# A change to a kernel

A Trainium2 kernel in raw Bass. Each change is traced through the code before it is run; then its result is given, and at the end why.

## The inputs

From the reference program:

~~~python
D_MODEL = 1024
BATCH = 1
SEQ = 512
DEPTH = 1
CHUNK = 64
EPS = 1e-6
RWKV_HEAD = 64
RWKV_HEADS = 8
RWKV_WIDTH = RWKV_HEADS * RWKV_HEAD
DECAY_LORA = 64
ICLR_LORA = 64
GATE_LORA = 128
GN_EPS = 64e-5
MLSTM_HEADS = 4
MLSTM_DK = 64
MLSTM_DV = 128
MLSTM_QK = MLSTM_HEADS * MLSTM_DK
MLSTM_WIDTH = MLSTM_HEADS * MLSTM_DV
CONV_WIDTH = 4
GATE_SOFTCAP = 15.0
MIX_WIDTH = RWKV_WIDTH + MLSTM_WIDTH
RWKV_COLS = 3 * RWKV_WIDTH + DECAY_LORA + ICLR_LORA + GATE_LORA
MLSTM_COLS = 2 * MLSTM_QK + 2 * MLSTM_WIDTH + 2 * MLSTM_HEADS
IN_COLS = RWKV_COLS + MLSTM_COLS
N_GROUPS = 4
EXPERTS_PER_GROUP = 8
N_EXPERTS = N_GROUPS * EXPERTS_PER_GROUP
TOP_K = 2
D_EXPERT = 256
D_CONV = D_MODEL
CONV_WIDTH_2 = 31
SSM_EXPAND = 2
D_INNER = SSM_EXPAND * D_MODEL
HEAD_DIM = 64
N_SSM_HEADS = D_INNER // HEAD_DIM
D_STATE = 128
SSM_CONV_WIDTH = 4
D_XBC = D_INNER + 2 * N_GROUPS * D_STATE
D_FF = ((8 * D_MODEL // 3 + 255) // 256) * 256
NORM_EPS = 1e-6
LN_EPS = 1e-5
def setup_inputs(seed=0):
    out = dict(first_inputs(seed))
    for name, value in second_inputs(seed + 1).items():
        if name != "x":
            out[name + "_2"] = value
    return out
def setup_inputs(seed=0):
    import zlib
    import numpy as np
    out = dict(_drawn_inputs(seed))
    spreads = {}
    factors = {'ada_b': 4.462,
     'mix_norm_w': 7.935,
     'rwkv_w_up': 22.04,
     'rwkv_k_k': 200.0,
     'rwkv_k_a': 4.494,
     'rwkv_gn_w': 64.0,
     'rwkv_gn_b': 200.0,
     'mlstm_conv_b': 200.0,
     'mlstm_i_b': 64.0,
     'mlstm_hn_w': 64.0,
     'ffn_norm_w': 31.816,
     'moe_b_group': 64.0,
     'moe_b_router': 64.0,
     'b_ada_mix_2': 5.571,
     'conv_dw_b_2': 8.0,
     'conv_ln_w_2': 3.976,
     'conv_ln_b_2': 35.732,
     'ssm_conv_b_2': 8.0,
     'd_skip_2': 8.0,
     'ssm_norm_w_2': 3.068,
     'b_ada_ffn_2': 4.781,
     'rwkv_w0': 8.0,
     'mlstm_conv_w': 8.0,
     'mlstm_f_b': 8.0}
    for name, (base, spread) in spreads.items():
        noise = np.random.default_rng([zlib.crc32(name.encode()), seed]).standard_normal(out[name].shape)
        drawn = base * np.exp(spread * noise) if base else spread * noise
        out[name] = __import__('jax').numpy.asarray(drawn.astype(out[name].dtype))
    for name, factor in factors.items():
        out[name] = (out[name] * factor).astype(out[name].dtype)
    return out
~~~

## The kernel

This version passes the check below. Parts that the changes do not touch are left out, as marked.

~~~python
from contextlib import ExitStack
import numpy as np
import concourse.bass as bass
from concourse import mybir
ALU = mybir.AluOpType
ACT = mybir.ActivationFunctionType
F32 = mybir.dt.float32
F32R = mybir.dt.float32r
AX = mybir.AxisListType
P = 128
T = 512
D = 1024
LN_EXP = "natural_log_exp_and_others"
KD = D // P
TT = T // P
RING = 6
MORE = 18
UNIT = 8 * P
PAD = 4
TP = T + PAD
RW = 4
R_TILES = 14
M_TILES = 12
# ... lines 24 to 27 left out
NE = 32
PAIRS = NE // 2
PAIR_UNITS = 12
MOE_FIRST = 34
# ... lines 32 to 35 left out
EG = 8
# ... lines 37 to 39 left out
COLUMNS = [
# ... lines 41 to 44 left out
    ("mlstm_conv_w", 16), ("mlstm_conv_b", 4), ("mlstm_hn_w", 4), ("mlstm_i_b", 1),
# ... lines 46 to 52 stand in the diff
    COL[_name] = NCOL
# ... lines 54 to 59 left out
CON, NCON = {}, 0
for _name, _n in CONSTS:
    CON[_name] = NCON
# ... lines 63 to 68 left out
MODS = 96
MOD_EARLY = 16
MOD_ARENA = 32
MOD_LATE = 40
MOD_OUT = 64
MOD_RING = 4
FIRST = 6
SH_M, SC_M, G_M, SH_F, SC_F, G_F = (8 * i for i in range(6))
# ... lines 77 to 106 stand in the diff
    "ln_var_done": ("kk_sum_done", 4),
# ... lines 108 to 119 left out
    "group_mean": ("r_a", 4),
# ... lines 121 to 131 stand in the diff
    "ln_square": ("gate_r", 4),
# ... lines 133 to 232 left out
        self.engine, self.semaphore, self.count = engine, semaphore, 0
# ... lines 234 to 238 left out
def two_block_program(nc, x_d, w_d, mod_w_d, c_d, col_d, con_d, sma_d, lora_d, combine_d, h_d, y_d, x_kept_d, out_d):
    with ExitStack() as ctx:
        signals = {}
        def S(name):
            while name in GOES_ON:
                name = GOES_ON[name][0]
            if name not in signals:
                signals[name] = ctx.enter_context(nc.semaphore(name))
            return signals[name]
        def at_count(name, n):
            semaphore = S(name)
            while name in GOES_ON:
                name, before = GOES_ON[name]
                n = n + before
            return semaphore, n
        base = {}
        def sb(name, shape):
            base[name] = -(-nc.sbuf_base // 32) * 32
            return ctx.enter_context(nc.sbuf_tensor(name, shape, F32))
        def halves(name, over, offset, *shape):
            return nc.alloc_sbuf_tensor_at(name, [P, *shape], F32R, offset=base[over] + 4 * offset)
        ring = sb("ring", [P, RING, UNIT])
        xT = sb("xT", [P, KD, T])
        hT = sb("hT", [P, KD, T])
        col = sb("col", [P, NCOL])
        con = sb("con", [P, NCON])
        sma = sb("sma", [P, NSMA])
        mod = sb("mod", [P, 96])
        late = sb("late", [P, 3, D])
# ... lines 268 to 273 left out
        AW = 29920
        arena = sb("arena", [P, AW])
        bank = [ctx.enter_context(nc.psum_tensor(f"bank{b}", [P, T], F32)) for b in range(8)]
        def area(offset, *shape):
            n = int(np.prod(shape))
            assert offset + n <= AW, (offset, n)
            v = arena[:, offset:offset + n]
            if len(shape) == 2:
                v = v.rearrange("p (a b) -> p a b", a=shape[0])
            if len(shape) == 3:
                v = v.rearrange("p (a b c) -> p a b c", a=shape[0], b=shape[1])
            return v
# ... lines 286 to 289 left out
        def row_to_all(row, rows, lo=0):
            i = CON["ident"] + row
            return con[lo:lo + rows, i:i + 1].broadcast_to([rows, P])
        def row_to_half(row, rows):
            i = CON["ident"] + row
            return con[0:rows, i:i + 1].broadcast_to([rows, 64])
        ident, ones, head_ones = constant("ident"), constant("ones"), constant("head_ones")
        gates_w = sma[:, SMA["gates"]:SMA["gates"] + 64].rearrange("p (k n) -> p k n", k=8)
# ... lines 298 to 305 stand in the diff
        hi_ring_2 = halves("hi_ring_2", "arena", AW - 2 * UNIT, 2, UNIT)
# ... lines 307 to 329 left out
        first_w = area(6192, FIRST, UNIT)
# ... lines 331 to 336 stand in the diff
        gates_lo_r = halves("gates_lo", "sma", SMA["gates"], 8, 8)
        gates_hi_r = ctx.enter_context(nc.sbuf_tensor("gates_hi", [P, 8, 8], F32R))
        ring_r = halves("lo_ring", "ring", 0, RING, UNIT)
        hT_r = halves("h_lo", "hT", 0, KD, T)
# ... lines 341 to 343 left out
        m_proj = area(0, M_TILES, TP)
# ... lines 345 to 359 left out
        def x_in(t, lo=0, n=T):
            return r_proj[:, t, PAD + lo:PAD + lo + n]
        at = {}
# ... lines 363 to 369 left out
        def m_rows(row, lo=0, n=T):
# ... lines 371 to 446 left out
        def pe_head_sums(pe, mm, take):
            for h in range(MH):
                out = take(("m_sum", h), ("m_std", h + 1))
                pe.wait_ge(*at_count("m_square", h + 1))
                mm(out[:, :], ones, m_square[:, h, :]).then_inc(S("m_sum_done"), 1)
        def act_mlstm_gates(act, steps):
            act.wait_ge(*at_count("gate_bias", 2))
# ... lines 454 to 461 left out
            act.activation(m_rows(f_row), m_rows(f_row), ACT.Ln, bias=column("one", rows=MH)).then_inc(S("forget"), 1)
        def act_q_k(act):
# ... lines 464 to 469 stand in the diff
                act.activation(v_tok[:, tt, :], bank[at[("v_tok", tt)]][:, :], ACT.Copy).then_inc(S("v_tok"), 1)
# ... lines 471 to 617 left out
        u_tok = area(0, TT, 512)
# ... lines 619 to 625 stand in the diff
        prod = ring_words[:, 8 * 512:8 * 768].rearrange("p (q n) -> p q n", q=8)
# ... lines 627 to 630 left out
        def chains(k):
            first = 4 * (k // 2) + k % 2
# ... lines 633 to 639 left out
        def of_chains(x, k, lo=0, hi=256):
            first, last = chains(k)
            return x[:, first:last + 1:last - first, lo:hi]
        def by_chain(x):
# ... lines 644 to 650 stand in the diff
                mm(out[:, :], lora_up[0:64, n * P:n * P + P], r_proj[0:64, WA_TILE, PAD:TP]).then_inc(S("lora_done"), 1)
# ... lines 652 to 664 stand in the diff
                mm(out[:, :], head_ones, bonus[:, n, :]).then_inc(S("bonus_done"), 1)
            r_f, k_f, v_f = r_proj[:, 0:4, PAD:TP], r_proj[:, 4:8, PAD:TP], r_proj[:, 8:12, PAD:TP]
            def turn(i, src, tt):
# ... lines 668 to 673 left out
            def pairs(kind, tt, rhs):
                out = [take((kind, 2 * tt + par), ("pairs", (0 if kind == "ab" else 8) + 2 * tt + par + 1)) for par in range(2)]
                for j in range(4):
                    for i, lhs in enumerate((b_in, k_f)):
                        for c in range(2):
                            tok = slice(tt * P + 64 * c, tt * P + 64 * c + 64)
                            into = chunk_half(1 - c if kind == "ab" and i == 0 else c)
                            for par in range(2):
                                rows = slice(64 * par, 64 * par + 64)
# ... lines 683 to 699 left out
            def level_zero(k):
                for x, q in enumerate(chains(k)):
                    pe.wait_ge(*at_count("level", n_level(0, k, x)))
                turned = take(("turned", 0, k), ("inv", n_level(0, k, 0)))
# ... lines 704 to 725 left out
            def right(l, k):
                pe.wait_ge(*at_count("inv", n_level(l - 1, k, 1)))
                if l < 5:
                    turned = take(("turned", l, k), ("inv", n_level(l, k, 0)))
# ... lines 730 to 748 left out
            def beside(s):
# ... lines 750 to 753 left out
# ... lines 754 to 759 stand in the diff
# ... lines 760 to 762 left out
            for k in range(4):
# ... lines 764 to 766 left out
                def one(x, q, rows, half, c, i):
# ... lines 768 to 771 left out
            for two in range(2):
                out = [take(("w_t", two, c), ("w_t", 2 * two + c + 1)) for c in range(2)]
                for a in range(2):
                    for i in range(4):
                        for par in range(2):
                            q, h = 4 * two + 2 * a + par, 2 * i + par
                            for c in range(2):
                                rows = slice(64 * c, 64 * c + 64)
# ... lines 780 to 784 left out
            def keys_values(c):
                tt, rows = c // 2, slice(64 * (c % 2), 64 * (c % 2) + 64)
# ... lines 787 to 851 left out
        def act_rwkv(act, steps, upper_out):
# ... lines 853 to 858 stand in the diff
            act.wait_ge(*at_count("y_mlstm", MH))
# ... lines 860 to 865 stand in the diff
            act.preload_act_table_set(LN_EXP)
# ... lines 867 to 878 stand in the diff
                act.activation(cum_inv[:, n, :], sums[:, n, :], ACT.Exp, scale=DECAY).then_inc(S("cum"), 1)
                act.activation(cum_p[:, n, :], sums[:, n, :], ACT.Exp, scale=-DECAY).then_inc(S("cum"), 1)
# ... lines 881 to 886 stand in the diff
            act.wait_ge(*at_count("r_ready", RW))
            def turned(i, tt):
                act.wait_ge(*at_count("r_turned", 4 * i + tt + 1))
                act.activation((v_tok_r, kk_tok, b_tok, k_tok_r)[i][:, tt, :], bank[at[("r_tok", i, tt)]][:, :], ACT.Copy).then_inc(S("r_tok"), 1)
            def product(l, k):
# ... lines 892 to 894 left out
# ... lines 895 to 902 stand in the diff
                    act.activation(ab[:, q, 256:512], bank[at[("bv", q)]][:, 0:256], ACT.Copy).then_inc(S("bv"), 1)
            product(1, 0)
            for s in range(20):
# ... lines 906 to 911 left out
# ... lines 912 to 918 stand in the diff
                                   four(bank[at[("u", q)]][:, 0:256]), ACT.Copy).then_inc(S("u"), 1)
            for two in range(2):
                for c in range(2):
                    act.wait_ge(*at_count("w_done", 2 * two + c + 1))
                    into = w_t[:, :, two * 256:two * 256 + 256].rearrange("p n (a c t) -> p n a c t", a=2, c=2)[:, :, :, c, :]
                    act.activation(into, bank[at[("w_t", two, c)]][:, :].rearrange("p (a n t) -> p n a t", a=2, n=4), ACT.Copy).then_inc(S("w_t"), 1)
# ... lines 925 to 929 left out
            def rate_out(tt):
                act.wait_ge(*at_count("gn_var_done", tt + 1))
                if tt:
                    act.wait_ge(*at_count("gn_scaled", tt))
# ... lines 934 to 973 left out
        def dve_rwkv(dve, steps, modulate, mod_bias, half_add):
# ... lines 975 to 1014 left out
            def masked(kind, q, into, mask):
# ... lines 1016 to 1018 left out
                if kind == "ab":
                    m = constant(mask, 0, 64).rearrange("p (a t) -> p a t", a=1).broadcast_to([P, 8, 64])
                    dve.tensor_tensor(into[0].rearrange("p (h t) -> p h t", h=8), bank[at[(kind, q)]][:, :].rearrange("p (h t) -> p h t", h=8), m, ALU.mult).then_inc(S("pairs"), 1)
                else:
                    dve.tensor_tensor(four(into[0]), out[:, 0, :, :], m, ALU.mult)
                    dve.tensor_tensor(four(into[1]), out[:, 1, :, :], m, ALU.mult).then_inc(S("pairs"), 1)
# ... lines 1025 to 1034 left out
            for k in range(4):
                for part, (name, lo) in enumerate((("turned", 256), ("plain", 0))):
# ... lines 1037 to 1043 stand in the diff
                for part, (name, lo) in enumerate((("turned", 256), ("plain", 0))):
# ... lines 1045 to 1047 left out
                    x = of_chains(inv2, k, lo, lo + 256)
                    dve.tensor_tensor(x, x, by_chain(bank[at[(name, l, k)]][:, :]), ALU.subtract).then_inc(S("inv"), 1)
# ... lines 1050 to 1058 stand in the diff
                    y = y_rwkv[:, n, tt * P:tt * P + P]
                    last = dve.scalar_tensor_tensor(y, y, column("rwkv_gn_w", n), gn_rate[:, n, :], ALU.mult, ALU.mult)
                last.then_inc(S("gn_scaled"), 1)
# ... lines 1062 to 1067 left out
            for c in range(2 * TT):
                tt, half = divmod(c, 2)
                rows = slice(64 * half, 64 * half + 64)
# ... lines 1071 to 1102 left out
            dve.tensor_tensor(y, y, gate_r[:, :, tt * P:tt * P + P], ALU.mult).then_inc(S("y_last"), 1)
            dve.wait_ge(*at_count("y_hi", MH + TT))
            dve.tensor_tensor(y_rwkv_r[:, :, tt * P:tt * P + P], y, y_hi_r[:, 0:RW, tt * P:tt * P + P].bitcast(F32), ALU.subtract).then_inc(S("y_last"), 1)
# ... lines 1106 to 1145 left out
        first, second = area(7656, TT, EG), area(7696, TT, EG)
# ... lines 1147 to 1163 left out
        flag_f = area(9920, 1)
# ... lines 1165 to 1182 stand in the diff
            return 12 * p + 16 if p < PAIRS - 1 else 12 * p + 8
# ... lines 1184 to 1186 left out
        def pe_moe(pe, mm, flip, take, unit, freed):
# ... lines 1188 to 1213 left out
            for n in range(2 * TT):
                for i in range(2):
                    half = slice(CAP_E * i, CAP_E * i + CAP_E)
                    last = mm(out[half, 0:2 * PAIRS].rearrange("p (v e) -> p v e", v=2), slot_of[:, n, :],
                              slot_value[:, :, n, i:NE:2], n == 0, n == 2 * TT - 1)
            last.then_inc(S("slots_done"), 1)
# ... lines 1220 to 1227 stand in the diff
            pe.wait_ge(*at_count("flag", 1))
# ... lines 1229 to 1496 left out
            def rows_out(p, par):
                for i in range(2):
                    act.wait_ge(*at_count("rows_turned", p * 2 + (i + 1)))
                    for n in range(4):
                        k = 4 * i + n
                        last = act.activation(rows_t[:, par, k * P:k * P + P], bank[i][:, n * P:n * P + P], ACT.Identity,
                                              bias=mod[:, SH_F + k:SH_F + k + 1], scale=gain[:, k:k + 1])
                    last.then_inc(S("expert_in"), 1)
# ... lines 1505 to 2128 left out
            dve.tensor_tensor(row_dtw[0:NE, :], row_tmp[0:NE, :], row_dt[0:NE, :], ALU.mult).then_inc(S("rows"), 1)
# ... lines 2130 to 2363 left out
        def pool_split(pool, first, count, before, homes=2):
# ... lines 2365 to 2368 left out
                pool.tensor_tensor(hi, w, column("zero").broadcast_to([P, UNIT]), ALU.add).then_inc(S("split_hi"), 1)
# ... lines 2370 to 2380 left out
            pool.tensor_tensor(gates_hi_r[:, :, :], gates_w, column("zero").rearrange("p (a b) -> p a b", a=1).broadcast_to([P, KD, 8]), ALU.add).then_inc(S("gates_hi"), 1)
# ... lines 2382 to 2390 left out
            def mm(out, lhsT, rhs, start=True, stop=True):
                return pe.matmul(out, lhsT, rhs, start=start, stop=stop, skip_group_check=True)
            def flip(out, x):
                return pe.matmul(out, x, ident, start=True, stop=True, is_transpose=True, skip_group_check=True)
            rotation = [8]
            def take(key, freed_by, b=None):
                if b is None:
                    b = turn[0] % rotation[0]
                    turn[0] = (b + 1) % rotation[0]
                if freed[b] is not None:
                    pe.wait_ge(*at_count(*freed[b]))
                freed[b] = freed_by
                at[key] = b
                return bank[b]
# ... lines 2405 to 2571 left out
        def _(sp):
            def load_mod(i):
                if i < MOD_ARENA:
                    slot, into = i % MOD_RING, mod_ring[:, i % MOD_RING, :]
                    if i >= MOD_RING:
                        sp.wait_ge(*at_count("mod_used", i - MOD_RING + 1))
# ... lines 2578 to 2590 stand in the diff
                    sp.wait_ge(*at_count("unit_done", u - RING + 1))
                into = first_w[:, u, :] if u < FIRST else ring[:, u % RING, :]
                sp.dma_start(into, w_d[u]).then_inc(S(f"landed{u % RING}"), 16)
            x_flat = xT[:, :, :].rearrange("p a b -> p (a b)")
            sp.dma_start(silu_c, c_d[0:1, :].broadcast_to([P, D])).then_inc(S("c_landed"), 16)
# ... lines 2596 to 2598 left out
            for u in range(FIRST):
                load_unit(u)
                if u == 2:
                    sp.dma_start(col[:, :], col_d).then_inc(S("columns_landed"), 16)
# ... lines 2603 to 2606 left out
            sp.dma_start(con[:, :], con_d).then_inc(S("consts_landed"), 16)
            sp.dma_start(sma[:, :], sma_d).then_inc(S("smalls_landed"), 16)
            sp.dma_start(late[:, 1, :], lora_d).then_inc(S("smalls_landed"), 16)
            for i in range(MOD_EARLY, MOD_EARLY + MOD_RING):
                load_mod(i)
            in_units = M_TILES + R_TILES
            for i in range(MOD_EARLY + MOD_RING, MOD_ARENA):
                if i % 2 == 0:
                    load_unit(2 * RING + (i - MOD_EARLY - MOD_RING) // 2)
                load_mod(i)
            for u in range(3 * RING, in_units):
                load_unit(u)
                if u == 3 * RING:
# ... lines 2620 to 2631 stand in the diff
                load_unit(u)
            sp.dma_start(x_flat, x_d).then_inc(S("x_landed"), 16)
# ... lines 2634 to 2668 stand in the diff
                sp.wait_ge(*at_count(f"h_stored{par}", 16 * TT // 2))
# ... lines 2670 to 2674 left out
            def load_late(u):
                sp.wait_ge(*at_count("unit_done", u - RING + 1))
                sp.dma_start(ring[:, u % RING, :], w_d[u]).then_inc(S(f"landed{u % RING}"), 16)
# ... lines 2678 to 2683 left out
            for u in range(start, start + RING):
                sp.wait_ge(*at_count("unit_done", MOE_FIRST + ups_before(PAIRS - 3) + 2 + u - start + 1))
                sp.dma_start(ring[:, u % RING, :], w_d[u]).then_inc(S(f"landed{u % RING}"), 16)
# ... lines 2687 to 2721 left out
        def _(act):
# ... lines 2723 to 2736 left out
            in_units = M_TILES + R_TILES
# ... lines 2738 to 2747 left out
            def r_tile(t):
# ... lines 2749 to 2751 left out
                act.activation(x_in(t), bank[at[("r", t)]][:, :], ACT.Copy).then_inc(S("r_proj"), 1)
# ... lines 2753 to 2768 left out
            for t in range(11, R_TILES):
# ... lines 2770 to 2776 stand in the diff
                if k in (2, 4):
# ... lines 2778 to 2803 left out
        def _(dve):
            steps = Steps(dve, S("vector_step"))
            def modulate(lo, hi):
                for i in range(lo, hi):
                    if i < MOD_ARENA:
# ... lines 2809 to 2826 stand in the diff
                both = slice(SH_M + k, SC_M + k + 1, SC_M - SH_M)
                bias = slice(COL["ada_b"] + SH_M + k, COL["ada_b"] + SC_M + k + 1, SC_M - SH_M)
                steps.mark(dve.tensor_tensor(mod[:, both], mod[:, both], col[:, bias], ALU.add))
# ... lines 2830 to 2838 left out
            for k in range(KD):
                steps.wait()
                dve.scalar_tensor_tensor(hT[:, k, :], xT[:, k, :], gain[:, k:k + 1], rstd[:, 1, :], ALU.mult, ALU.mult).then_inc(S("norm_mix_scaled"), 1)
# ... lines 2842 to 2848 left out
                dve.tensor_scalar(m_small[0:MH, i:i + 1], column(name, rows=MH), 1 / CAP, None, ALU.mult).then_inc(S("gate_bias"), 1)
# ... lines 2850 to 2916 left out
        def _(pool):
            pool.memset(m_proj[:, :, 0:PAD], 0.0).then_inc(S("pads"), 1)
            pool.memset(early_ones, 1.0).then_inc(S("ones"), 1)
            pool_lower(pool, FIRST, M_TILES + R_TILES - FIRST, FIRST)
            def lower_out(j):
                u = OUT_FIRST + j
                pool.wait_ge(*at_count("split_hi", u + 1))
                pool.tensor_tensor(ring_r[:, u % RING, :], ring[:, u % RING, :], hi_unit(u).bitcast(F32), ALU.subtract).then_inc(S("split"), 1)
# ... lines 2925 to 2929 left out
            pool.tensor_tensor(dt_hi_r[:, :, :], dt_w, column("zero").rearrange("p (a b) -> p a b", a=1).broadcast_to([P, KD, 32]), ALU.add).then_inc(S("dt_hi"), 1)
            pool.wait_ge(*at_count("dt_hi", 1))
# ... lines 2932 to 2938 stand in the diff
# ... lines 2939 to 2941 left out
    t = w.reshape(kt, P, n // P, P).transpose(2, 1, 0, 3)
# ... lines 2943 to 2945 left out
def weight_stream(a):
    w_in, w2 = a["w_in"][0], a["w_in_2"][0]
    parts = [_units(w_in, slice(1792, 1792 + 1536)), _units(w_in, slice(0, 1792))]
    w_out = a["w_out"][0]
    halves = _units(np.concatenate([w_out[512:], w_out[:512]])).reshape(4, 2, P, 2, 512)
    parts += [halves.transpose(3, 0, 2, 1, 4).reshape(KD, P, UNIT)]
    down = a["moe_w_down"][0].reshape(NE, 2, P, D)
# ... lines 2953 to 2960 stand in the diff
                  for i in range(2) for h in range(2)]
        parts += [_units(w2, slice(z0 + 512 * g, z0 + 512 * g + 512)),
                  _units(w2, slice(x0 + 2048 + 128 * g, x0 + 2048 + 128 * g + 128)),
                  _units(w2, slice(x0 + 2560 + 128 * g, x0 + 2560 + 128 * g + 128)),
# ... lines 2965 to 2973 left out
    for n in range(F_TILES):
        parts += [f_in[n:n + 1], f_in[F_TILES + n:F_TILES + n + 1]]
    parts += [_units(a["w_ffn_down_2"][0])]
# ... lines 2977 to 2983 stand in the diff
        v = v.reshape(-1, P).T
        out[:, COL[name]:COL[name] + v.shape[1]] = v
    for name, _ in COLUMNS:
        if name == "d_skip_2":
            put(name, np.repeat(a[name][0], 64))
        elif name in ("mlstm_i_b", "mlstm_f_b"):
            out[:4, COL[name]] = a[name][0]
        elif name in ("dt_bias_2", "a_log_2"):
# ... lines 2992 to 3029 left out
    rows = lambda w: w.reshape(KD, P, -1).transpose(1, 0, 2).reshape(P, -1)
# ... lines 3031 to 3063 left out
~~~

## The check

Each version is built for the chip and then run in the instruction-level simulator with its race detector on. The run must end, and the outputs must be finite and agree with the reference within bounds. A version can fail by a data race, a semaphore race, a deadlock, NaN or inf, wrong values, a read of memory that it has not written, or a refusal by the build. The simulator fills memory that was never written with NaN and refuses most reads of bytes that still belong to an earlier tile. The race detector takes semaphore waits and drains, with what follows from them, as order. Queue order serves between TensorE's matmuls and transposes, except in the row-tile case below; on another engine it does not order a compute instruction's write after an earlier compute instruction's read, whatever the distance. It also counts as data races, when nothing orders them, two engines on one PSUM bank and 32-partition quadrant, reads included; two matmuls from different row tiles of one tiling mode into one bank and quadrant; and two Pool instructions in which different Q7 cores both read or both write the same 16 partitions, the cores being counted from each operand's start partition. A wait on an engine's compute instruction covers its earlier compute instructions. Most reads of SBUF or PSUM bytes last written under another tensor's name are refused, padding included.

## Change 1, to the kernel above

~~~diff
--- before.py
+++ after.py
@@ -46,7 +46,7 @@
     ("mlstm_f_b", 1), ("conv_dw_w_2", TAPS * 8), ("conv_dw_b_2", 8), ("conv_ln_w_2", 8),
     ("conv_ln_b_2", 8), ("ssm_conv_w_2", 4 * 24), ("ssm_conv_b_2", 24), ("ssm_norm_w_2", 16),
     ("d_skip_2", 16), ("dt_bias_2", 1), ("a_log_2", 1),
-    ("eps_norm", 1), ("eps_gn", 1), ("eps_ln", 1), ("one", 1), ("zero", 1), ("kk_floor", 1), ("kk_floor_off", 1), ("eps_square", 1),
+    ("eps_norm", 1), ("eps_gn", 1), ("eps_ln", 1), ("one", 1), ("zero", 1), ("kk_floor", 1), ("kk_floor_off", 1), ("eps_square", 1), ("c", 8), ("c_2", 8),
 ]
 COL, NCOL = {}, 0
 for _name, _n in COLUMNS:
@@ -77,30 +77,33 @@
 SH_2, SC_2, G_2, SH_3, SC_3, G_3 = (48 + 8 * i for i in range(6))
 GOES_ON = {
     "moe_w0": ("v_turned", 4),
-    "dt_done": ("moe_w0", 192),
+    "dt_done": ("moe_w0", 96),
     "moe_w1": ("gate_cols_done", 1),
-    "b_turned": ("moe_w1", 192),
+    "b_turned": ("moe_w1", 96),
     "moe_w2": ("max_done", 4),
-    "ssm_cols_done": ("moe_w2", 192),
+    "ssm_cols_done": ("moe_w2", 96),
     "moe_w3": ("inter_done", 4),
-    "cb_done": ("moe_w3", 192),
+    "cb_done": ("moe_w3", 96),
     "moe_w4": ("k_turned", 2),
-    "x_turned": ("moe_w4", 160),
-    "moe_w5": ("qk_done", 4),
-    "states_done": ("moe_w5", 160),
+    "x_turned": ("moe_w4", 80),
+    "mod_turned": ("qk_done", 4),
+    "moe_w5": ("mod_turned", 2),
+    "states_done": ("moe_w5", 80),
     "moe_w6": ("exp_m_done", 4),
-    "acs_done": ("moe_w6", 160),
-    "moe_w7": ("num_done", 4),
-    "pair_acs_done": ("moe_w7", 160),
+    "acs_done": ("moe_w6", 80),
+    "mod_cols": ("num_done", 4),
+    "moe_w7": ("mod_cols", 2),
+    "pair_acs_done": ("moe_w7", 80),
     "moe_w8": ("den_done", 4),
-    "y_off_done": ("moe_w8", 160),
+    "y_off_done": ("moe_w8", 80),
     "moe_w9": ("m_state_done", 3),
-    "y_diag_done": ("moe_w9", 160),
-    "moe_w10": ("m_sum_done", 4),
-    "group_sum_done": ("moe_w10", 160),
+    "y_diag_done": ("moe_w9", 80),
+    "mod_rows_out": ("m_sum_done", 4),
+    "moe_w10": ("mod_rows_out", 6),
+    "group_sum_done": ("moe_w10", 80),
     "moe_w11": ("lora_done", 12),
     "moe_w12": ("c_landed", 16),
-    "moe_w13": ("c_2_landed", 16),
+    "moe_w13": ("x_landed_b", 16),
     "moe_w14": ("bonus_out", 4),
     "moe_w15": ("y_rwkv", 3),
     "ln_mean_done": ("moe_w11", 160),
@@ -121,11 +124,12 @@
     "group_gain": ("m_state", 3),
     "ln_log": ("smalls_landed", 32),
     "later": ("x_landed", 32),
-    "c_2_landed": ("x_landed_b", 16),
     "mod_landed_a": ("pads", 2),
     "mod_landed_b": ("gates_done", 2),
-    "gn_scaled": ("gate_bias", 2),
-    "y_last": ("m_proj", 12),
+    "silu_col": ("gate_bias", 2),
+    "gn_scaled": ("silu_col", 1),
+    "mod_rows": ("m_proj", 12),
+    "y_last": ("mod_rows", 6),
     "bonus_b": ("r_proj", 14),
     "c_3_landed": ("columns_landed", 16),
     "mod_landed_out": ("consts_landed", 16),
@@ -298,8 +302,10 @@
         router_w = sma[:, SMA["router"]:SMA["router"] + 288].rearrange("p (k n) -> p k n", k=8)
         dt_w = sma[:, SMA["dt"]:SMA["dt"] + 256].rearrange("p (k n) -> p k n", k=8)
         silu_c = late[:, 0, :]
-        LATE_SLOTS = [(0, late[:, 1, :], 128), (1, late[:, 2, :], 256), ("_a", arena[:, 0:D], 0), ("_b", arena[:, D:2 * D], 0)]
-        OUT_SLOTS = [(0, late[:, 1, :], 224), (1, late[:, 2, :], 352), ("_out", arena[:, 8192:8192 + D], 0)]
+        OUT_SLOTS = [(0, late[:, 1, :], 256), (1, late[:, 2, :], 384), ("_out", arena[:, 8192:8192 + D], 0)]
+        ROW_LANDED = [(0, 128), (1, 256), ("_a", 0), ("_b", 0)]
+        ROW_FIRST = 2
+        silu_col = sb("silu_col", [P, 2 * KD])
         lora_up, g_up = late[:, 1, 0:512], late[:, 1, 512:D]
         router_b = sma[:, SMA["router_b"]:SMA["router_b"] + 36]
         hi_ring_1 = [halves("hi_ring_1a", "arena", 23656, UNIT), halves("hi_ring_1b", "arena", 27752, UNIT)]
@@ -331,6 +337,8 @@
         first_lo_r = halves("first_lo", "arena", 6192, FIRST, UNIT)
         first_hi_r = halves("first_hi", "arena", 13416, FIRST, UNIT)
         early_ones = area(6192 + FIRST * UNIT, P)
+        def n_used(i):
+            return i if i <= MOD_LATE else i - (MOD_OUT - MOD_LATE)
         def mod_column(i):
             return i if i >= MOD_EARLY else (SC_M if i % 2 == 0 else SH_M) + i // 2
         in_h_hi_r = halves("in_h_hi", "xT", 0, KD, T)
@@ -464,6 +472,7 @@
             for t in range(4):
                 act.wait_ge(*at_count("m_conv", 16 + t - 3))
                 act.activation(q_k[:, t, :], q_k[:, t, :], ACT.Silu, bias=column("mlstm_conv_b", t)).then_inc(S("q_k"), 1)
+            act.activation(silu_col[:, :], col[:, COL["c"]:COL["c"] + 2 * KD], ACT.Silu).then_inc(S("silu_col"), 1)
         def act_v_tok(act):
             for tt in range(TT):
                 act.wait_ge(*at_count("v_turned", tt + 1))
@@ -619,7 +628,6 @@
         r_b, r_k = area(25704, 2 * TT, 256), area(27752, 2 * TT, 256)
         level_t = area(4128, 2 * TT, 256)
         gn_square, gn_rate = area(4128, RW, P), area(4640, RW, P)
-        silu_c2 = area(12384, D)
         ab = xT
         ring_words = ring[:, :, :].rearrange("p a b -> p (a b)")
         inv2 = ring_words[:, 0:8 * 512].rearrange("p (q n) -> p q n", q=8)
@@ -644,7 +652,28 @@
             return x.rearrange("p (x n) -> p x n", x=2)
         def four(x):
             return x.rearrange("p (h t) -> p h t", h=4)
+        def mod_rows_in(b):
+            return late[:, 2, b % 4 * P:b % 4 * P + P] if b < 4 else late[:, 2, 512 + b % 4 * P:512 + b % 4 * P + P]
         def pe_rwkv(pe, mm, flip, take, out_half):
+            def mod_rows(b):
+                slot, before = ROW_LANDED[b % 4]
+                out = take(("mod_rows", b), ("mod_rows_out", b + 1))
+                pe.wait_ge(*at_count("silu_col", 1))
+                pe.wait_ge(*at_count(f"mod_landed{slot}", before + 64 * (b // 4 + 1)))
+                for k in range(KD):
+                    for j in range(4):
+                        n = 4 * b + j
+                        c = (KD if MOD_LATE + n >= 48 else 0) + k
+                        last = mm(out[32 * j:32 * j + 32, 0:P], silu_col[:, c:c + 1].broadcast_to([P, 32]),
+                                  ring[:, (ROW_FIRST + n) % RING, k * P:k * P + P], k == 0, k == KD - 1)
+                last.then_inc(S("mod_rows"), 1)
+            def mod_columns(b, count):
+                out = take(("mod_cols", b), ("mod_cols", b // 4 + 1))
+                pe.wait_ge(*at_count("mod_rows_out", b + count))
+                for i in range(count):
+                    last = flip(out[:, i * P:i * P + P], mod_rows_in(b + i))
+                last.then_inc(S("mod_turned"), 1)
+            mod_rows(0)
             pe.wait_ge(*at_count("r_lora", 2))
             for n in range(RW):
                 out = take(("decay_up", n), ("rate", n + 1))
@@ -652,13 +681,18 @@
             for n in range(RW):
                 out = take(("a_up", n), ("r_a", n + 1))
                 mm(out[:, :], lora_up[64:128, n * P:n * P + P], r_proj[64:128, WA_TILE, PAD:TP]).then_inc(S("lora_done"), 1)
+            mod_rows(1)
             for n in range(RW):
                 out = take(("kk_sum", n), ("kk_floor", n + 1))
                 pe.wait_ge(*at_count("kk_square", n + 1))
                 mm(out[:, :], head_ones, kk_square[:, n, :]).then_inc(S("kk_sum_done"), 1)
+            mod_rows(2)
             for n in range(RW):
                 out = take(("g_up", n), ("gate_r", n + 1))
                 mm(out[:, :], g_up[:, n * P:n * P + P], r_proj[:, G_TILE, PAD:TP]).then_inc(S("lora_done"), 1)
+            mod_rows(3)
+            mod_rows(4)
+            mod_rows(5)
             for n in range(RW):
                 out = take(("bonus_sum", n), ("bonus_out", n + 1))
                 pe.wait_ge(*at_count("bonus_in", n + 1))
@@ -754,6 +788,8 @@
                 elif s >= 8:
                     i = (s - 8) // 4
                     turn(i + 1, (kk, b_in, k_f)[i], s % 4)
+            mod_columns(0, 4)
+            mod_columns(4, 2)
             left(1, 0)
             for s in range(20):
                 if s < 19:
@@ -853,6 +889,10 @@
             act.wait_ge(*at_count("shifted", R_TILES))
             act.activation(r_proj[0:64, WA_TILE, PAD:TP], r_proj[0:64, WA_TILE, PAD:TP], ACT.Tanh).then_inc(S("r_lora"), 1)
             act.activation(x_in(G_TILE), x_in(G_TILE), ACT.Sigmoid).then_inc(S("r_lora"), 1)
+            def rows_out(b):
+                act.wait_ge(*at_count("mod_rows", b + 1))
+                act.wait_ge(*at_count("mod_used", MOD_LATE))
+                act.activation(mod_rows_in(b), bank[at[("mod_rows", b)]][:, 0:P], ACT.Copy).then_inc(S("mod_rows_out"), 1)
             for n in range(RW):
                 act.wait_ge(*at_count("kk_raw", n + 1))
                 act.activation(kk_square[:, n, :], kk[:, n, :], ACT.Square).then_inc(S("kk_square"), 1)
@@ -860,6 +900,7 @@
             for n in range(RW):
                 act.wait_ge(*at_count("lora_done", n + 1))
                 act.activation(rate[:, n, :], bank[at[("decay_up", n)]][:, :], ACT.Sigmoid, bias=column("rwkv_w0", n)).then_inc(S("rate"), 1)
+            rows_out(0)
             for n in range(RW):
                 act.wait_ge(*at_count("lora_done", RW + n + 1))
                 act.activation(b_in[:, n, :], bank[at[("a_up", n)]][:, :], ACT.Sigmoid, bias=column("rwkv_a0", n)).then_inc(S("r_a"), 1)
@@ -867,12 +908,14 @@
             for n in range(RW):
                 act.wait_ge(*at_count("kk_sum_done", n + 1))
                 act.activation(kk_gain[:, n, :], bank[at[("kk_sum", n)]][:, :], ACT.Relu, bias=column("kk_floor_off")).then_inc(S("kk_floor"), 1)
+            rows_out(1)
             act.wait_ge(*at_count("kk_floor", RW))
             for n in range(RW):
                 steps.mark(act.activation(kk_gain[:, n, :], kk_gain[:, n, :], ACT.Ln, bias=column("kk_floor")))
             steps.wait()
             for n in range(RW):
                 act.activation(kk_gain[:, n, :], kk_gain[:, n, :], ACT.Exp, scale=-0.5).then_inc(S("kk_std"), 1)
+            rows_out(2)
             for n in range(RW):
                 act.wait_ge(*at_count("rate_before", n + 1))
                 act.activation(rate[:, n, :], rate[:, n, :], ACT.Exp, scale=-DECAY).then_inc(S("cum"), 1)
@@ -881,6 +924,8 @@
             for n in range(RW):
                 act.wait_ge(*at_count("lora_done", 2 * RW + n + 1))
                 act.activation(gate_r[:, n, :], bank[at[("g_up", n)]][:, :], ACT.Copy).then_inc(S("gate_r"), 1)
+            for b in range(3, 6):
+                rows_out(b)
             for n in range(RW):
                 act.wait_ge(*at_count("bonus_done", n + 1))
                 act.activation(bonus[:, n, :], bank[at[("bonus_sum", n)]][:, :], ACT.Copy).then_inc(S("bonus_out"), 1)
@@ -895,8 +940,6 @@
                 act.activation(of_chains(prod, k), by_chain(bank[at[("ox", l, k)]][:, :]), ACT.Copy).then_inc(S("prod"), 1)
             for tt in range(TT):
                 turned(0, tt)
-            act.wait_ge(*at_count("c_2_landed", 16))
-            act.activation(silu_c2, silu_c2, ACT.Silu).then_inc(S("silu_c"), 1)
             for k in range(4):
                 for x, q in enumerate(chains(k)):
                     act.wait_ge(*at_count("bv_done", 2 * k + x + 1))
@@ -912,7 +955,6 @@
                 if s >= 8:
                     turned((s - 8) // 4 + 1, s % 4)
             for k in range(4):
-                act.wait_ge(*at_count("mod_used", MOD_OUT))
                 for x, q in enumerate(chains(k)):
                     act.wait_ge(*at_count("u_done", 2 * k + x + 1))
                     act.activation(u_tok[:, q // 2, :].rearrange("p (n two d) -> p n two d", n=4, two=2)[:, :, q % 2, :],
@@ -1037,7 +1079,6 @@
                     dve.wait_ge(*at_count("xox_done", n_level(0, k, part)))
                     dve.tensor_tensor(of_chains(inv2, k, lo, lo + 256).rearrange("p x (h t) -> p x h t", h=4), eye,
                                       bank[at[(name, 0, k)]][:, :].rearrange("p (x h t) -> p x h t", x=2, h=4), ALU.subtract).then_inc(S("inv"), 1)
-                modulate(MOD_LATE + k, MOD_LATE + k + 1)
             for s in range(20):
                 l, k = 1 + s // 4, s % 4
                 dve.wait_ge(*at_count("inv", n_level(l - 1, k, 1)))
@@ -1050,9 +1091,15 @@
                 if s in (0, 2, 4, 6):
                     for q in (s, s + 1):
                         masked("rp", q, [r_b[:, q, :], r_k[:, q, :]], "causal64")
-                done = [MOD_LATE + 4 + min(20, x + sum(x > y for y in (9, 11, 13, 15))) for x in (s, s + 1)]
-                modulate(*done)
-            mod_bias(MOD_LATE, MOD_OUT)
+                if s in (1, 3):
+                    b, count = ((0, 4), (4, 2))[s // 2]
+                    lo, hi = MOD_LATE + 4 * b, MOD_LATE + 4 * b + 4 * count
+                    dve.wait_ge(*at_count("mod_turned", s // 2 + 1))
+                    turned = bank[at[("mod_cols", b)]][:, 0:count * P].rearrange("p (b n) -> p b n", b=count)[:, :, 0:P:32]
+                    dve.tensor_tensor(mod[:, lo:hi].rearrange("p (b j) -> p b j", j=4), turned,
+                                      col[:, COL["ada_b"] + lo:COL["ada_b"] + hi].rearrange("p (b j) -> p b j", j=4), ALU.add).then_inc(S("mod_cols"), 1)
+            dve.wait_ge(*at_count("mod_cols", 2))
+            dve.engine_nop().then_inc(S("mod"), 1)
             def scaled(tt):
                 dve.wait_ge(*at_count("gn_std", tt + 1))
                 for n in range(RW):
@@ -1165,18 +1212,28 @@
         ranked_pick = area(10000, 2, TT * NE)
         picked, rank = area(10000, TT, NE), area(10128, TT, NE)
         slot_of = area(10300, 2 * TT, CAP_E)
-        more_ring = area(AW - MORE * UNIT, MORE, UNIT)
-        hT_units = hT[:, :, :].rearrange("p k t -> p (k t)").rearrange("p (u n) -> p u n", n=UNIT)
-        more = lambda *places: [more_ring[:, y, :] for y in places]
-        up_slots = [more(12, 13, 14, 15, 16, 17, 0, 1),
-                    more(2, 8) + [ring[:, (MOE_FIRST + y) % RING, :] for y in range(RING)],
-                    [hT_units[:, y, :] for y in range(4)] + [late[:, y, :] for y in range(3)] + [con[:, CON["levels"] + 2 * P:CON["levels"] + 2 * P + UNIT]]]
-        down_slots = [more(9, 10, 11, 3), more(4, 5, 6, 7)]
+        more_ring = area(11368, MORE, UNIT)
+        def two_units(x, first):
+            return x.rearrange("p a b -> p (a b)")[:, first * UNIT:(first + 2) * UNIT]
+        more = lambda *firsts: [two_units(more_ring, y) for y in firsts]
+        up_slots = [more(12, 14, 16, 0),
+                    more(2) + [two_units(ring, (MOE_FIRST + y) % RING) for y in (0, 2, 4)],
+                    [two_units(hT, 0), two_units(hT, 2), two_units(late, 0)]]
+        last_up = [late[:, 2, :], con[:, CON["levels"] + 2 * P:CON["levels"] + 2 * P + UNIT]]
+        down_slots = [more(8, 10), more(4, 6)]
         dense_h = area(7168, KD, T)
+        def apart(p, x):
+            return p % 3 == 2 and x in (6, 7)
         def moe_home(p, x):
             if x < 8:
-                return up_slots[p % 3][x], f"moe_w{4 * (p % 3) + x // 2}", p // 3
-            return down_slots[p % 2][x - 8], f"moe_w{12 + 2 * (p % 2) + (x - 8) // 2}", p // 2
+                landed, turn = f"moe_w{4 * (p % 3) + x // 2}", p // 3
+                if apart(p, x):
+                    return last_up[x % 2], landed, turn * 32 + 32
+                slot = up_slots[p % 3][x // 2]
+            else:
+                landed, turn = f"moe_w{12 + 2 * (p % 2) + (x - 8) // 2}", p // 2
+                slot = down_slots[p % 2][(x - 8) // 2]
+            return slot[:, x % 2 * UNIT:x % 2 * UNIT + UNIT], landed, turn * 16 + 16
         def ups_before(p):
             return 12 * p - 4 if p else 0
         def downs_before(p):
@@ -1220,8 +1277,8 @@
             u0 = at["moe_units"] = unit[0]
             assert u0 == MOE_FIRST
             def weights(p, x):
-                slot, landed, turn = moe_home(p, x)
-                pe.wait_ge(*at_count(landed, turn * 32 + 32))
+                slot, landed, count = moe_home(p, x)
+                pe.wait_ge(*at_count(landed, count))
                 return slot
             for b in range(8):
                 pe.wait_ge(*at_count(*freed[b]))
@@ -2578,13 +2635,10 @@
                 elif i < MOD_LATE:
                     slot, into = 1, late[:, 2, :]
                     sp.wait_ge(*at_count("mod_used", i))
-                elif i < MOD_OUT:
-                    slot, into, _ = LATE_SLOTS[(i - MOD_LATE) % 4]
-                    sp.wait_ge(*at_count("mod_used", max(MOD_LATE, i - 3)))
                 else:
                     slot, into, _ = OUT_SLOTS[(i - MOD_OUT) % 3]
                     if i >= MOD_OUT + 3:
-                        sp.wait_ge(*at_count("mod_used", i - 2))
+                        sp.wait_ge(*at_count("mod_used", n_used(i - 2)))
                 sp.dma_start(into, mod_w_d[mod_column(i)]).then_inc(S(f"mod_landed{slot}"), 16)
             def load_unit(u):
                 if u >= 2 * RING:
@@ -2620,12 +2674,19 @@
                     load_mod(MOD_ARENA)
                 if u >= 22:
                     load_mod(MOD_ARENA + u - 21)
+            def load_rows(n):
+                if n < RING:
+                    sp.wait_ge(*at_count("unit_done", in_units - RING + n + 1))
+                else:
+                    sp.wait_ge(*at_count("mod_rows", (n - RING) // 4 + 1))
+                sp.dma_start(ring[:, (ROW_FIRST + n) % RING, :], mod_w_d[MOD_LATE + n]).then_inc(S(f"mod_landed{ROW_LANDED[n // 4 % 4][0]}"), 16)
+            assert in_units % RING == ROW_FIRST
             for i in range(MOD_ARENA + 5, MOD_LATE):
                 load_mod(i)
-            sp.wait_ge(*at_count("lora_done", 3 * RW))
-            sp.dma_start(silu_c2, c_d[1:2, :].broadcast_to([P, D])).then_inc(S("c_2_landed"), 16)
-            for i in range(MOD_LATE, MOD_OUT):
-                load_mod(i)
+                for n in range(2):
+                    load_rows(2 * (i - MOD_ARENA - 5) + n)
+            for n in range(RING, MOD_OUT - MOD_LATE):
+                load_rows(n)
             sp.wait_ge(*at_count("u", 2 * TT))
             sp.wait_ge(*at_count("w_t", 4))
             for u in range(in_units, in_units + 2):
@@ -2634,35 +2695,38 @@
             for u in range(in_units + 2, MOE_FIRST):
                 load_unit(u)
             def load_expert(p, x):
-                slot, landed, _ = moe_home(p, x)
-                sp.dma_start(slot, w_d[MOE_FIRST + p * PAIR_UNITS + x]).then_inc(S(landed), 16)
+                u = MOE_FIRST + p * PAIR_UNITS + x
+                landed = moe_home(p, x)[1]
+                both = w_d[u:u + 2].rearrange("a p n -> (a p n)").rearrange("(p m) -> p m", p=P)
+                if apart(p, x):
+                    for i, slot in enumerate(last_up):
+                        sp.dma_start(slot, both[:, i * UNIT:i * UNIT + UNIT]).then_inc(S(landed), 16)
+                else:
+                    slot = up_slots[p % 3][x // 2] if x < 8 else down_slots[p % 2][(x - 8) // 2]
+                    sp.dma_start(slot, both).then_inc(S(landed), 16)
             def load_up(p):
-                for x in range(8):
-                    if p >= 3 and x % 2 == 0:
+                for x in range(0, 8, 2):
+                    if p >= 3:
                         sp.wait_ge(*at_count("unit_done", MOE_FIRST + ups_before(p - 3) + x + 2))
                     load_expert(p, x)
             def load_down(p):
-                for x in range(8, PAIR_UNITS):
-                    if p >= 2 and x % 2 == 0:
+                for x in range(8, PAIR_UNITS, 2):
+                    if p >= 2:
                         sp.wait_ge(*at_count("unit_done", MOE_FIRST + downs_before(p - 2) + x - 6))
                     load_expert(p, x)
             sp.wait_ge(*at_count("y_in_done", 2 * TT))
-            for x in range(6):
+            for x in range(0, 6, 2):
                 load_expert(0, x)
-            sp.wait_ge(*at_count("mod_used", MOD_OUT))
-            for x in range(6, 8):
-                load_expert(0, x)
+            load_expert(0, 6)
             load_expert(1, 0)
             sp.wait_ge(*at_count("y_last", 2))
             sp.wait_ge(*at_count("y_lo", 7))
-            load_expert(1, 1)
-            for x in range(8, 11):
+            for x in range(8, PAIR_UNITS, 2):
                 load_expert(0, x)
-            for x in range(2, 8):
-                sp.wait_ge(*at_count("unit_done", MOE_FIRST + x - 2 - RING + 1))
+            for x in range(2, 8, 2):
+                sp.wait_ge(*at_count("unit_done", MOE_FIRST + x - RING))
                 load_expert(1, x)
             sp.wait_ge(*at_count("unit_done", MOE_FIRST))
-            load_expert(0, 11)
             sp.wait_ge(*at_count("norm_ffn_sum", 1))
             load_down(1)
             for par in range(2):
@@ -2770,7 +2834,7 @@
                 r_tile(t)
             def upper_out(j):
                 if j == 0:
-                    act.wait_ge(*at_count("mod_used", MOD_OUT))
+                    act.wait_ge(*at_count("mod", 4))
                 act_upper(act, OUT_FIRST + j)
             act_rwkv(act, steps, upper_out)
             for k in range(KD):
@@ -2809,18 +2873,15 @@
                         slot, landed, w = i % MOD_RING, 16 * (i // MOD_RING + 1), mod_ring[:, i % MOD_RING, :]
                     elif i < MOD_LATE:
                         slot, landed, w = 1, 16 * (MOD_ARENA // MOD_RING + i - MOD_ARENA + 1), late[:, 2, :]
-                    elif i < MOD_OUT:
-                        slot, w, before = LATE_SLOTS[(i - MOD_LATE) % 4]
-                        landed = before + 16 * ((i - MOD_LATE) // 4 + 1)
                     else:
                         slot, w, before = OUT_SLOTS[(i - MOD_OUT) % 3]
                         landed = before + 16 * ((i - MOD_OUT) // 3 + 1)
                     dve.wait_ge(*at_count(f"mod_landed{slot}", landed))
-                    if i in (0, 48, MOD_OUT):
-                        dve.wait_ge(*at_count("silu_c", 1 + (0, 48, MOD_OUT).index(i)))
-                    dve.scalar_tensor_tensor(w, w, 1.0, silu_c2 if 48 <= i < MOD_OUT else silu_c, ALU.mult, ALU.mult, accum_out=mod[:, mod_column(i):mod_column(i) + 1]).then_inc(S("mod_used"), 1)
+                    if i in (0, MOD_OUT):
+                        dve.wait_ge(*at_count("silu_c", 1 + (0, MOD_OUT).index(i)))
+                    dve.scalar_tensor_tensor(w, w, 1.0, silu_c, ALU.mult, ALU.mult, accum_out=mod[:, mod_column(i):mod_column(i) + 1]).then_inc(S("mod_used"), 1)
             def mod_bias(lo, hi):
-                dve.wait_ge(*at_count("mod_used", hi))
+                dve.wait_ge(*at_count("mod_used", n_used(hi)))
                 dve.tensor_tensor(mod[:, lo:hi], mod[:, lo:hi], col[:, COL["ada_b"] + lo:COL["ada_b"] + hi], ALU.add).then_inc(S("mod"), 1)
             def early_gain(k):
                 dve.wait_ge(*at_count("mod_used", 2 * k + 2))
@@ -2932,7 +2993,7 @@
             pool.tensor_tensor(dt_lo_r[:, :, :], dt_w, dt_hi_r[:, :, :].bitcast(F32), ALU.subtract).then_inc(S("dt_lo"), 1)
             pool_lower(pool, at["first_split"], MIX_UNITS, SPLIT_1)
             pool_split(pool, MIX_FIRST + MIX_UNITS, 4 * KD, SPLIT_1 + MIX_UNITS)
-            pool.wait_ge(*at_count("mod_used", MODS))
+            pool.wait_ge(*at_count("mod_used", n_used(MODS)))
             pool_split(pool, FFN_FIRST, at["splits"] - (FFN_FIRST - MIX_FIRST), SPLIT_1 + FFN_FIRST - MIX_FIRST, 3)
 def _units(w, columns=None):
     w = w if columns is None else w[:, columns]
@@ -2953,8 +3014,8 @@
     for p in range(PAIRS):
         gate_up = [np.concatenate([a["moe_w_gate"][0, e], a["moe_w_up"][0, e]], axis=1).reshape(4, 2, P, 512).transpose(0, 2, 1, 3).reshape(4, P, UNIT)
                    for e in (2 * p, 2 * p + 1)]
-        parts += [np.stack(gate_up, axis=1).reshape(8, P, UNIT)]
-        parts += [down[2 * p:2 * p + 2].transpose(1, 0, 2, 3).reshape(4, P, D)]
+        parts += [np.stack(gate_up, axis=1).transpose(0, 2, 1, 3).reshape(8, P, UNIT)]
+        parts += [down[2 * p:2 * p + 2].transpose(1, 2, 0, 3).reshape(4, P, D)]
     x0, z0 = 4096, 2048
     for g in range(NG):
         parts += [_units(w2, slice(1024 * h + 128 * (2 * g + i), 1024 * h + 128 * (2 * g + i) + 128))
@@ -2977,7 +3038,10 @@
     return np.concatenate(parts)
 def modulation_weights(a):
     w = np.concatenate([a["ada_w"][0], a["w_ada_mix_2"][0], a["w_ada_ffn_2"][0]], axis=1)
-    return np.ascontiguousarray(w.T).reshape(MODS, P, D)
+    rows = np.ascontiguousarray(w.T).reshape(MODS, P, D)
+    between = slice(MOD_LATE * P, MOD_OUT * P)
+    rows[MOD_LATE:MOD_OUT] = w[:, between].reshape(KD, P, MOD_OUT - MOD_LATE, P).transpose(2, 1, 0, 3).reshape(MOD_OUT - MOD_LATE, P, D)
+    return rows
 def column_array(a):
     out = np.zeros((P, NCOL), np.float32)
     def put(name, v):
~~~

### Trace

1. The diff, hunk by hunk.
   - COLUMNS gains "c" and "c_2" (8 columns each).
   - GOES_ON halves most moe_w totals and chains mod_turned, mod_cols, mod_rows_out, silu_col and mod_rows. c_2_landed goes.
   - LATE_SLOTS goes, ROW_LANDED and ROW_FIRST come. silu_col is [P,16].
   - n_used is added. ACT makes silu_col after q_k.
   - silu_c2 goes. PE gains mod_rows (6 blocks) and mod_columns (2 transpose groups). ACT gains rows_out into late[:, 2, :].
   - DVE loses modulate(40..63) and gains two adds and an engine_nop.
   - more_ring moves from 11488 to 11368. Expert loads become pairs of units.
   - SP loads rows 40..63 into ring through load_rows.
   - mod_used counts skip 24. The host layouts of the expert weights and of modulation rows 40..63 change.

2. Layout of the modulation product. `rows[MOD_LATE:MOD_OUT]` becomes [n, p, k*P+f] = w[k*P+p, n*P+f]. The matmul contracts p with silu_col[:, c] and sums over k. Block b puts n=4b+j on partitions 32j..32j+31. The transpose and the step `0:P:32` pick j=0..3, and mod gets columns 40+4b+j. From n=8 (column 48) c adds KD, which is c_2. The values are right, if column_array's left-out default puts c and c_2 like the other names.

3. Do four column groups in one bank clear one another? Start clears bank × quadrants written, and each j has its own quadrant. The Trainium skill's PSUM page says groups in different quadrants of one bank are independent. All have the same row tile (128 rows). This is legal.

4. Ring slots. in_units=26 and 26%6=2. Row n=0 takes slot 2, last held by unit 20, and waits unit_done 21. Row 5 takes slot 1 (unit 25) and waits 26. Row 6 overwrites row 0 after mod_rows 1, row 9 overwrites row 3 after 1, row 10 overwrites row 4 (block 1) after 2, and row 23 overwrites row 17 (block 4) after 5. The reuse of bytes is ordered.

5. Counts waited by PE in mod_rows. Block 0: mod_landed0, 128+64. Block 1: mod_landed1, 256+64. Blocks 2 and 3: _a and _b at 64. Block 4: 128+128 on semaphore 0. Block 5: 256+128 on semaphore 1. The bases agree: slot 0 had 8 ring loads (128), and slot 1 had 8 plus the 8 loads 32..39 (256). The totals match.

6. Are earlier waits on those semaphores still clear of the new increments? The SP loop runs i=37, 38, 39:
   - load_mod(37), rows 0, 1;
   - load_mod(38), rows 2, 3;
   - load_mod(39), rows 4, 5.
   Rows 0..3 go to mod_landed0. Its last old wait is for load 28 at 128, and load_mod(37) first waits mod_used 37, so that wait has passed.

7. Rows 4 and 5: `ROW_LANDED[n // 4 % 4]` gives entry 1, which is "mod_landed1". load_mod(39) takes the branch `slot, into = 1, late[:, 2, :]` and increments the same semaphore. Before load 39 is issued, mod_used 39 guarantees 240. DVE waits for load 39 with landed = 16*(8+39-32+1) = 256. Row 4 is issued right after load 39 and waits only unit_done 26-6+4+1 = 25.

8. Does that wait order row 4 after DVE's wait at 256? Unit 24 is a PE input-projection unit; its product does not use modulation vector 39. Nothing printed makes unit_done 25 follow mod_used 40. With load 39 and row 4 both in flight, 240 + 8 + 8 reaches 256 before load 39 has fully landed. The DMA page of the Trainium skill warns of exactly two in-flight DMAs on one semaphore, and DMAs on one queue are not completion-ordered.

9. Did the removed code hold that order? Loads 40..63 waited `mod_used, max(MOD_LATE, i - 3)`, so at least 40: DVE had consumed load 39 before any new increment of mod_landed1. That wait went with the branch, and load_rows has no counterpart. ACT's `mod_used, MOD_LATE` in rows_out protects late[:, 2, :], not the semaphore. The place of modulate(39) among DVE instructions is in left-out lines; only an indirect chain to unit 24 could save it.

10. Other chained semaphores. silu_col follows gate_bias 2; ACT's preceding m_conv waits and its gates step wait for DVE, with call order left out. mod_rows follows m_proj 12: PE waits silu_col first. mod_rows_out and mod_cols follow PE counts, and their writers wait for later PE instructions. mod_rows 6 precedes y_last, since DVE has waited mod_turned. These hold as far as printed.

11. Expert loads. p%3==0 has 6 turns, 96; the others have 5, 80. w11 has two DMAs a turn for the split pair, 160, and its count is turn*32+32. Unit_done for pair x is MOE_FIRST+x-RING: x=2 gives 30, covering units 28 and 29 in ring slots 4 and 5. Any continuation of moe_w12..15 is left out. Host pair layout: partition p holds both units side by side, matching `both`.

12. more_ring at 11368: units 12, 14 and 16 begin at 23656, 25704 and 27752, the starts of hi_ring_1a, r_b and r_k; the end, 29800, is under 29920. Units 2 and 3 now load right after y_in_done, where unit 3 used to wait unit_done MOE_FIRST. The new range is 13416..15464 instead of reaching 15584; the tenant's definition is left out, so this stays open.

13. PSUM freeing: mod_rows(b) is freed by mod_rows_out b+1 and mod_cols by 1 and 2. The DVE adds have one PSUM input and one SBUF input, which is legal. n_used(64)=40 and n_used(65)=41 match the 40 early uses. No deadlock shows: ACT's rows_out follow PE's order of blocks.

14. Weighing: the firmest fault is row 4's increment of mod_landed1 while DVE's wait at 256 for load 39 may still be pending. It is a semaphore race by order alone, on ordinary schedules, and comes early. The open item in step 12 would be met later. The forecast is that the race detector reports a semaphore race on mod_landed1.

Verdict before the run: it fails with a semaphore race (chance of passing: 19 in 100).

### Result

The version failed with a semaphore race.

~~~text
SemaphoreRace: DVE (I-14738) waits for semaphore $147 mod_landed1 >= 256, which can be met by SP (I-11868) (incremented it to 256) and also by SP (I-11870) (incremented it to 272): on hardware the wait may pass after either.
~~~

## Trying a fix

Steps 7 to 9 found this fault. The increment to 256 is load 39 and that to 272 is row 4, both on mod_landed1; DVE's wait for 256 belongs to load 39. The repair tried here orders row 4 after that wait, as the removed wait for `mod_used` 40 did.

~~~diff
--- before.py
+++ after.py
@@ -2676,4 +2676,6 @@
                     load_mod(MOD_ARENA + u - 21)
             def load_rows(n):
+                if n == 4:
+                    sp.wait_ge(*at_count("mod_used", MOD_LATE))
                 if n < RING:
                     sp.wait_ge(*at_count("unit_done", in_units - RING + n + 1))
~~~

DVE raises mod_used to 40 only after its wait for load 39, so row 4 and every later increment of mod_landed1 follow that wait. The counts stay the same. A deadlock is unlikely: load 39 is already issued, and rows_out(0) needs the same count before row 4's block can matter. The earlier loads into 13416..15464 and left-out waits on chained semaphores could still hide a second fault. Chance of passing: 77 in 100.

The patched version deadlocked.

~~~text
DeadlockException: Deadlock detected!
simulate(): machine quiescent with 57 timeline(s) still parked — deadlock:
  core 0 I-11912: parked on SemWait { wait: SyncWait { sync_type: semaphore, id: 170, ant_name: Some("u"), wait_mode: sem_ge_imm, wait_value: Some(8), wait_reg: None }, receive_overhead_ns: 0 }
  core 0 I-12845: parked on SemWait { wait: SyncWait { sync_type: semaphore, id: 167, ant_name: Some("ox_done"), wait_mode: sem_ge_imm, wait_value: Some(3), wait_reg: None }, receive_overhead_ns: 8 }
  core 0 I-12847: parked on DeviceAcquire { device: Engine { engine: Activation, component: WAIT_STAGE }, role: OTHER, parts: DeviceParts { mask: 65535, mode: 0 } }
  core 0 I-12849: parked on DeviceAcquire { device: Engine { engine: Activation, component: WAIT_STAGE }, role: OTHER, parts: DeviceParts { mask: 65535, mode: 0 } }
[cut]
~~~

### A second try, on top of the first

The semaphore race is gone; a deadlock that it hid now shows. ACT waits for ox_done to reach 3, which is likely left(1, 2). From `mod_columns`, the likely bank takes are two mod_cols, ox for steps 0 and 1, turned and plain for step 0, and two rp pairs: eight in all. With `rotation = [8]` the ninth, in left(1, 2), meets the first mod_cols bank and waits for mod_cols 1. DVE makes that add only at the end of s == 1, after products that PE issues behind left(1, 2), and the second at s == 3, though its bank comes next. SP at u and ACT are downstream; the list is cut. The lines under `if s in (1, 3):` set this off. Both adds must come before the s loop, where neither they nor PE's transposes need its later steps.

~~~diff
--- before.py
+++ after.py
@@ -1080,4 +1080,10 @@
                     dve.tensor_tensor(of_chains(inv2, k, lo, lo + 256).rearrange("p x (h t) -> p x h t", h=4), eye,
                                       bank[at[(name, 0, k)]][:, :].rearrange("p (x h t) -> p x h t", x=2, h=4), ALU.subtract).then_inc(S("inv"), 1)
+            for i, (b, count) in enumerate(((0, 4), (4, 2))):
+                lo, hi = MOD_LATE + 4 * b, MOD_LATE + 4 * b + 4 * count
+                dve.wait_ge(*at_count("mod_turned", i + 1))
+                turned = bank[at[("mod_cols", b)]][:, 0:count * P].rearrange("p (b n) -> p b n", b=count)[:, :, 0:P:32]
+                dve.tensor_tensor(mod[:, lo:hi].rearrange("p (b j) -> p b j", j=4), turned,
+                                  col[:, COL["ada_b"] + lo:COL["ada_b"] + hi].rearrange("p (b j) -> p b j", j=4), ALU.add).then_inc(S("mod_cols"), 1)
             for s in range(20):
                 l, k = 1 + s // 4, s % 4
@@ -1092,11 +1098,4 @@
                     for q in (s, s + 1):
                         masked("rp", q, [r_b[:, q, :], r_k[:, q, :]], "causal64")
-                if s in (1, 3):
-                    b, count = ((0, 4), (4, 2))[s // 2]
-                    lo, hi = MOD_LATE + 4 * b, MOD_LATE + 4 * b + 4 * count
-                    dve.wait_ge(*at_count("mod_turned", s // 2 + 1))
-                    turned = bank[at[("mod_cols", b)]][:, 0:count * P].rearrange("p (b n) -> p b n", b=count)[:, :, 0:P:32]
-                    dve.tensor_tensor(mod[:, lo:hi].rearrange("p (b j) -> p b j", j=4), turned,
-                                      col[:, COL["ada_b"] + lo:COL["ada_b"] + hi].rearrange("p (b j) -> p b j", j=4), ALU.add).then_inc(S("mod_cols"), 1)
             dve.wait_ge(*at_count("mod_cols", 2))
             dve.engine_nop().then_inc(S("mod"), 1)
~~~

DVE now frees both mod_cols banks before step 0 of its loop, so left(1, 2) and the take after it find their counts without anything that PE issues later. The counts stay at 1 and 2, and the closing wait for mod_cols 2 still holds. The transposes need earlier PE work and ACT's six row copies. The left-out takes, the later expert loads and the moved more_ring remain as risks that neither run has reached. Chance of passing: 70 in 100.

The patched version passed the check.

The run confirms that both faults are gone: row 4 now follows the use of load 39, and both `mod_cols` banks are freed before DVE's s loop. The patch cures them and keeps the change. It adds an order: row 4, and every SP load behind it, now waits for `mod_used` 40. The bank count rested partly on left-out takes. The second try said that both adds must come before the s loop, which is stricter than needed: by its own bank count, the end of s == 0 would also come before anything that PE issues behind the ninth take (not run). The patched version was not run on a chip.

## Why change 1 failed

The deciding rule, given by both the message and the Trainium skill's DMA page, is that a count must not be reachable by another in-flight DMA's increments. Before the change, loads 40..63 waited `mod_used` at `max(MOD_LATE, i - 3)`, at least 40, and that wait went with its branch.

The second fault has its own rule. A bank that `take` hands out again must be freed by an instruction that needs nothing PE issues after that `take`. The adds at s == 1 and s == 3 broke it: they stood behind DVE steps whose products PE issues later.

A chip could be harmed by the first: partial increments of row 4 can fill the count while load 39 is still landing, and DVE could read stale bytes of `late[:, 2, :]` (not run). The second is a cycle of waits, which would likely hang a chip as well (not run).

The trace in hindsight. Steps 7 to 9 decided the first fault and hold. Step 9 left open an indirect chain through the unprinted place of `modulate(39)`; the message settles that none orders the pair. Step 13 proved false in "No deadlock shows": it checked ACT's order and the freeing counts, but not how many banks PE takes between `mod_columns` and the DVE adds that free them. Its sentence on the `mod_cols` counts needed that further step. The doubts of steps 2 and 12, on an unprinted default and an unprinted tenant at 13416, did not come true: the patched version touches neither place and passed.

To carry over. When new DMAs reuse a counted semaphore and the branch that issued the old ones is removed, list that branch's waits and check that the first new increment is still ordered after the last earlier wait on the semaphore, or after the increments that this wait counts. When new bank takes are added, count the takes up to each bank's reuse and check that its release needs nothing that PE issues after that reuse.
